# A change to a kernel

A Trainium2 kernel in raw Bass. Each change is traced through the code before it is run; then its result is given, and at the end why.

## The inputs

From the reference program:

~~~python
D_MODEL = 1024
BATCH = 1
SEQ = 512
DEPTH = 1
D_MIX = D_MODEL
D_A = D_MIX // 2
D_B = D_MIX - D_A
HEAD_DIM = 64
N_GROUPS_A = D_A // HEAD_DIM
N_GROUPS_B = D_B // HEAD_DIM
K_SHORT = 3
K_CONFORMER = 31
K_FFN = 3
D_FF = 2816
D_IN = 3 * D_A + 2 * D_B
RMS_EPS = 1e-6
LN_EPS = 1e-5
DEPTH_2 = 2
CHUNK = 64
N_MIXERS = 2
RET_HEADS = 4
RET_DK = D_MODEL // RET_HEADS
RET_DV = 2 * RET_DK
RET_QK = RET_HEADS * RET_DK
RET_VW = RET_HEADS * RET_DV
ROPE_BASE = 10000.0
ATT_HEADS = 16
ATT_DH = D_MODEL // ATT_HEADS
PAST_CHUNKS = 8
BAND_PAST = PAST_CHUNKS * CHUNK
BAND = (PAST_CHUNKS + 1) * CHUNK
MAX_REL = 256
REL_TABLE = MAX_REL + CHUNK
D_FF_2 = 4 * D_MODEL
EPS = 1e-6
_drawn_inputs = setup_inputs
def setup_inputs(seed=0):
    out = dict(first_inputs(seed))
    for name, value in second_inputs(seed + 1).items():
        if name != "x":
            out[name + "_2"] = value
    return out
def setup_inputs(seed=0):
    import zlib
    import numpy as np
    out = dict(_drawn_inputs(seed))
    spreads = {}
    factors = {'ln_b_b': 4.739,
     'ret_gn_g_2': 13.802,
     'att_rel_bias_2': 64.0,
     'mlp_norm_g_2': 4.615,
     'att_w_in_2': 3.485,
     'att_w_out_2': 3.43}
    for name, (base, spread) in spreads.items():
        noise = np.random.default_rng([zlib.crc32(name.encode()), seed]).standard_normal(out[name].shape)
        drawn = base * np.exp(spread * noise) if base else spread * noise
        out[name] = __import__('jax').numpy.asarray(drawn.astype(out[name].dtype))
    for name, factor in factors.items():
        out[name] = (out[name] * factor).astype(out[name].dtype)
    return out
~~~

## The kernel

This version passes the check below. Parts that the changes do not touch are left out, as marked.

~~~python
from contextlib import ExitStack
import concourse.bass as bass
from concourse import mybir
import numpy as np
F32 = mybir.dt.float32
F32R = mybir.dt.float32r
ALU = mybir.AluOpType
ACT = mybir.ActivationFunctionType
P = 128
SEQ = 512
D = 1024
KT = D // P
ST = SEQ // P
# ... lines 14 to 16 left out
TAPS = 31
PADC = TAPS // 2
UPW = SEQ + 2 * PADC
RET_HEADS = 4
ATT_HEADS = 16
# ... lines 22 to 39 left out
FIRST_TAP = [0, 0, TENSOR_TAPS, TENSOR_TAPS]
SQUARES_AFTER = {1: (0,), 3: (1, 2), 5: (3, 4), 7: (5, 6, 7)}
ADDS_AFTER = {3: (1,), 5: (2,), 7: (3, 4, 5, 6, 7)}
CONV_BANK = [5, 4, 5, 4]
X_LOADS = 4
BY_KEY = [0, 640, 1024, 512]
# ... lines 46 to 52 stand in the diff
    g = u - FIRST_TAP_UNIT
    return range(g, min(g + 1, TENSOR_TAPS)) if g >= 0 else range(0)
class Count:
    def __init__(self):
        self.n, self.turn, self.per = 0, None, 0
    def value(self, off=0):
        return self.n + off if self.turn is None else self.turn * self.per + (self.n + off)
    def beyond(self, k):
        return self.turn is not None or self.n > k
class Counts:
    def __init__(self, engine, sems):
        self.engine = engine
        self.of = {s: Count() for s in sems}
        self.block, self.unit = Count(), Count()
        self.latest = None
    def made(self, sem, k=1):
        self.of[sem].n += k
        self.latest = sem
        return k
    def next(self, sem, k=1):
        self.of[sem].n += k
        return self.of[sem].value()
    def now(self, sem):
        return self.of[sem].value()
    def own(self):
        return self.latest, self.of[self.latest].value()
    def repeat(self, turns, body):
        every = [*self.of.values(), self.block, self.unit]
        before = [x.n for x in every]
# ... lines 82 to 92 left out
def build(nc, phases, x_in, w_in, w_out, w_gate, w_up, w_down, ret_w_in, ret_w_out, att_w_in,
# ... lines 94 to 96 left out
    ctx = ExitStack()
    with ctx:
        def sb(name, shape, dt=F32):
            return ctx.enter_context(nc.sbuf_tensor(name, shape, dt))
        x = sb("x", [P, KT, SEQ])
        xh = sb("xh", [P, KT, SEQ], F32R)
        xl = sb("xl", [P, KT, SEQ], F32R)
        hh = sb("hid_hi", [P, KT, SEQ], F32R)
        hl = sb("hid_lo", [P, KT, SEQ], F32R)
        raw = sb("raw", [P, 2, 2048])
        wh = sb("w_hi", [P, 2, 2048], F32R)
        wl = sb("w_lo", [P, 2, 2048], F32R)
        qh = sb("q_hi", [P, 2, SEQ], F32R)
# ... lines 110 to 120 stand in the diff
        ident = sb("ident", [P, P])
# ... lines 122 to 128 stand in the diff
        diag = diag_rows[:, :].rearrange("p (i c) -> p i c", i=ST)
        ms, root, rc, t4 = (cols[:, 4 * k:4 * k + 4] for k in range(4))
        ms2, r1c = cols[:, 16:20], cols[:, 20:24]
        mv = cols[:, 24:32].rearrange("p (i c) -> p i c", c=2)
        mx, nmx, rs, rinv = (cols[:, 32 + 4 * k:36 + 4 * k] for k in range(4))
        bn = cols[:, 48:54]
        def part(at, *shape):
            n = int(np.prod(shape))
            v = work[:, at:at + n]
            return v if len(shape) == 1 else v.rearrange("p (a b) -> p a b", a=shape[0])
        upad, cacc, apad, gbuf, ybuf = (part(0, 4, UPW), part(2168, 4, SEQ), part(4216, 4, SEQ + 2),
                                        part(6272, 2, SEQ), part(7296, 2, SEQ))
        r_sq = gbuf[:, 0, :]
        ln_squares = [apad[:, t, 0:SEQ] for t in range(4)]
        x_squares, ext = part(0, KT, SEQ), work[0:ATT_HEADS, 7296:7936]
        gpad, gconv, gact, hval = part(3072, 2, SEQ + 2), part(4100, 2, SEQ), part(5124, 2, SEQ), part(6148, 2, SEQ)
# ... lines 145 to 151 stand in the diff
            if isinstance(r, int):
                return prm[:, at + r:at + r + 1]
            return prm[:, bass.ds(r + at, 1)]
        sems = []
        def sem(name):
            sems.append(ctx.enter_context(nc.semaphore(name)))
            return sems[-1]
# ... lines 159 to 163 left out
        unit_taken = sem("unit_taken")
        x_added = sem("x_added")
        x_ready = sem("x_ready")
        hid_ready = sem("hid_ready")
        hi_made = sem("hi_made")
# ... lines 169 to 173 left out
        turned = sem("turned")
        scores_done = sem("scores_done")
        mixed_done = sem("mixed_done")
        qk_ready = sem("qk_ready")
        pt_ready = sem("pt_ready")
        p_ready = sem("p_ready")
        s_taken = sem("s_taken")
        o_copied = sem("o_copied")
        dve_step = sem("dve_step")
# ... lines 183 to 191 left out
        out_stored = sem("out_stored")
        ones_set = sem("ones_set")
        u_ready = sem("u_ready")
        taps_made = sem("taps_made")
# ... lines 196 to 202 stand in the diff
            k = phases.index(f) + 1
            if k == len(phases):
                return ("final", "final_norm_g_2", 0)
            return {"ffn": ("norm", "norm_ffn_g", 0), "ret": ("double", "mix_norm_g_2", 0),
                    "mlp0": ("norm", "mlp_norm_g_2", 0), "att": ("norm", "mix_norm_g_2", 8),
                    "mlp1": ("norm", "mlp_norm_g_2", 8)}[phases[k]]
        @block.sync
        def _(sp):
            c = Counts(sp, sems)
            def load(matrix, k0, nk, c0, width):
# ... lines 213 to 215 left out
                dst = raw[:, slot, 0:nk * width].rearrange("p (k c) -> p k c", k=nk)
                rows = slice(k0, k0 + nk) if isinstance(k0, int) else bass.ds(k0, nk)
                wide = slice(c0, c0 + width) if isinstance(c0, int) else bass.ds(c0, width)
                src = matrix.rearrange("(k p) f -> p k f", p=P)[:, rows, wide]
                sp.dma_start(dst, src).then_inc(w_landed[slot], c.made(w_landed[slot], 16))
# ... lines 221 to 281 left out
        def _(pool):
            c = Counts(pool, sems)
            nc.gpsimd.memset(ones[:, :], 1.0).then_inc(ones_set, 1)
            def pair(i):
                for slot in range(2):
                    for half in range(2):
# ... lines 288 to 290 left out
                        nc.gpsimd.tensor_tensor(view[0], view[1], view[2].bitcast(F32), ALU.subtract).then_inc(w_lo, c.made(w_lo))
            c.repeat(n_blocks // 2, pair)
        @block.tensor
        def _(pe):
            c = Counts(pe, sems)
            banks = [4]
            def product(o, a, b, first, last):
                nc.tensor.matmul(o, a[0], b[0], start=first, stop=False, skip_group_check=True)
                nc.tensor.matmul(o, a[0], b[1], start=False, stop=False, skip_group_check=True)
                return nc.tensor.matmul(o, a[1], b[0], start=False, stop=last, skip_group_check=True)
            def weights(slot, width):
                return [t[:, slot, :].rearrange("p (k c) -> p k c", c=width) for t in (wh, wl)]
            def unit8(rhs, nk=KT, fresh=None, slot=None, half=None, ahead=1, between=None):
                slot = c.unit.n // 2 % 2 if slot is None else slot
                half = c.unit.n % 2 if half is None else half
                pe.wait_ge(w_lo, c.unit.value(ahead))
                others = banks[0] - 1 if fresh is None else fresh
                if c.unit.beyond(others):
                    pe.wait_ge(unit_taken, c.unit.value(-others))
                w = weights(slot, 256)
                for k in range(nk):
                    if between and k == nk // 2:
                        between()
                    a = [t[:, k, HALF * half:HALF * (half + 1)] for t in w]
# ... lines 315 to 321 stand in the diff
                w = weights(slot, 512)
# ... lines 323 to 328 stand in the diff
                    mm = product(ps[:, bank, :], a, [t[:, k0 + k, :] for t in rhs], k == 0, k == 3)
                mm.then_inc(unit_done, c.made(unit_done))
                c.unit.n += 1
            def unit_v(lhs):
                slot, half = c.unit.n // 2 % 2, c.unit.n % 2
                pe.wait_ge(w_lo, c.unit.value(2 - half))
                pe.wait_ge(unit_taken, c.unit.value(1 - banks[0]))
                w = weights(slot, 256)
                for m in range(2):
                    s = 2 * half + m
                    for k in range(KT):
                        a = [t[:, k, P * s:P * (s + 1)] for t in lhs]
                        mm = product(ps[:, c.unit.n % banks[0], 256 * m:256 * (m + 1)], a, [t[:, k, :] for t in w],
                                     k == 0, k == KT - 1)
                mm.then_inc(unit_done, c.made(unit_done))
                c.unit.n += 1
            def unit_value(n):
                slot, half = c.unit.n // 2 % 2, c.unit.n % 2
                pe.wait_ge(w_lo, c.unit.value(2 - half))
                if n < 2:
                    pe.wait_ge(unit_taken, c.unit.value(n - 2))
                w = weights(slot, 512)
                for s in (2 * half, 2 * half + 1):
                    for k in range(4):
                        a = [t[:, n // 2 * 4 + k, P * s:P * (s + 1)] for t in X]
                        mm = product(ps[:, s, :], a, [t[:, k, :] for t in w], n < 2 and k == 0, n >= 2 and k == 3)
                mm.then_inc(unit_done, c.made(unit_done))
                c.unit.n += 1
            def column_sums(src, col=0):
                for i in range(ST):
                    mm = nc.tensor.matmul(ps[:, 4, col + i:col + i + 1], src[:, P * i:P * (i + 1)], ones[:, 0:1],
                                          start=True, stop=True, skip_group_check=True)
                return mm
            def stats(second=None):
                pe.wait_ge(stats_in, c.next(stats_in))
                mm = column_sums(ssq)
                if second is not None:
                    mm = column_sums(second, 4)
                mm.then_inc(stats_done, c.made(stats_done))
            def spread():
                pe.wait_ge(stats_in, c.next(stats_in))
                for i in range(ST):
                    mm = nc.tensor.matmul(ps[:, 5, P * i:P * (i + 1)], ones[:, :], diag[:, i, :],
                                          start=True, stop=True, skip_group_check=True)
                mm.then_inc(stats_done, c.made(stats_done))
            X, H = (xh, xl), (hh, hl)
            def unit_pair(rhs, nk=KT, order=None, ready=None, fresh=False, across=False, between=None):
                order = order or list(range(nk))
                late = nk // 2
                for part in (order[:-late], order[-late:]):
                    for n in range(2):
# ... lines 380 to 389 left out
                        for k in part:
# ... lines 391 to 393 left out
                            mm = product(ps[:, (c.unit.n + n) % banks[0], :], a, [t[:, k, :] for t in rhs],
# ... lines 395 to 403 left out
            for f in phases:
# ... lines 405 to 448 left out
                if f == "ret":
                    def head(h, first=False):
# ... lines 451 to 460 left out
                        for j in range(ST):
                            n = SEQ - P * j
                            for t in range(2):
                                mm = product(ps[:, 4 + j, 0:n], [v[:, t, P * j:P * (j + 1)] for v in (kh, kl)],
                                             [v[:, t, P * j:SEQ] for v in (qh, ql)], t == 0, t == 1)
                            mm.then_inc(scores_done, c.made(scores_done))
                        unit_value(3)
                        unit8(X, fresh=1)
                        pe.wait_ge(unit_taken, c.unit.value(-1))
                        pe.wait_ge(pt_ready, c.next(pt_ready, 4))
                        for i in range(ST):
                            if i >= 2:
                                pe.wait_ge(o_copied, c.next(o_copied))
                            for j in range(i + 1):
                                at = BY_KEY[j] + P * (i - j)
                                mm = product(ps[:, 6 + i % 2, :], [v[:, at:at + P] for v in (pth, ptl)],
                                             [v[:, 4 + j, :] for v in (hh, hl)], j == 0, j == i)
                            mm.then_inc(mixed_done, c.made(mixed_done))
# ... lines 479 to 482 left out
                        for j in range(4):
                            for i in range(ST):
                                mm = nc.tensor.transpose(ps[:, 4 + j, P * i:P * (i + 1)],
                                                         o_sb[:, i, P * j:P * (j + 1)], ident[:, :])
                            mm.then_inc(turned, c.made(turned))
# ... lines 488 to 494 left out
                if f in ("mlp0", "mlp1"):
                    def chunk(i, first=False):
                        if first:
                            first_units(order)
                        for _ in range(4 if first else 0, 8):
                            unit8(X)
                        unit_pair(H, ready=hid_ready)
                        for _ in range(6):
                            unit8(H)
# ... lines 504 to 506 left out
                if f == "att":
                    banks[0] = 2
                    def qk_unit(n, between=None):
                        slot0 = (c.unit.n - n) // 2 % 2
# ... lines 511 to 534 stand in the diff
                                for i in range(j, ST):
                                    src = BY_QUERY[i] + P * j
                                    o = BY_KEY[j] - at + P * (i - j)
                                    mm = nc.tensor.transpose(ps[:, bank, o:o + P], probs[:, h % 2, src:src + P], ident[:, :])
# ... lines 539 to 551 stand in the diff
                    qk_unit(2, between=spread)
                    qk_unit(3)
# ... lines 554 to 594 stand in the diff
            stats()
            spread()
        @block.scalar
        def _(act):
# ... lines 599 to 606 left out
            def convert(n=1):
                for _ in range(n):
# ... lines 609 to 616 left out
                    nc.scalar.activation(view[0], view[1], ACT.Copy).then_inc(w_hi, c.made(w_hi))
# ... lines 618 to 624 left out
            def hi_of(dst, src):
                act.wait_ge(to_hi, c.next(to_hi))
                nc.scalar.activation(dst, src, ACT.Copy).then_inc(hi_made, c.made(hi_made))
            def prep(d, place, kind, name, row):
                act.wait_ge(x_added, c.next(x_added))
                if kind == "norm":
                    nc.scalar.activation(xh[:, d, :], x[:, d, :], ACT.Copy, scale=prow(name, row + d)).then_inc(hi_made, c.made(hi_made))
# ... lines 632 to 634 left out
                act.wait_ge(curve_made, c.now(curve_made))
                if kind == "final":
                    nc.scalar.activation(x[:, d, :], x[:, d, :], ACT.Copy, scale=prow(name, row + d)).then_inc(hi_made, c.made(hi_made))
                    return
                nc.scalar.activation(x[:, d, :], x[:, d, :], ACT.Copy, scale=prow("norm_final_g", d)).then_inc(act_step, c.made(act_step))
# ... lines 640 to 655 left out
            def value_hi(dst, c0):
                act.wait_ge(unit_done, c.unit.value(1))
                u, half = c.unit.n, c.unit.n % 2
                for m in range(2):
                    s = 2 * half + m
                    last = nc.scalar.activation(dst[:, s, c0:c0 + 256], ps[:, u % banks[0], 256 * m:256 * (m + 1)],
                                                ACT.Copy, scale=rc[:, s:s + 1])
                last.then_inc(hi_made, c.made(hi_made))
# ... lines 664 to 687 left out
            for f in phases:
# ... lines 689 to 746 left out
                if f == "ret":
                    def head(h, prepare=None):
# ... lines 749 to 754 left out
                        def v_unit(n):
                            act.wait_ge(unit_done, c.next(unit_done))
                            for s in (2 * n - 4, 2 * n - 3) if n >= 2 else ():
                                last = nc.scalar.activation(hh[:, 4 + s, :], ps[:, s, :], ACT.Copy, scale=rc[:, s:s + 1])
                            if n >= 2:
                                last.then_inc(hi_made, c.made(hi_made))
                            c.unit.n += 1
                            if n % 2:
                                convert(2)
# ... lines 764 to 775 left out
                        for i in range(ST):
                            act.wait_ge(mixed_done, c.next(mixed_done))
                            nc.scalar.activation(o_sb[:, i, :], ps[:, 6 + i % 2, :], ACT.Copy).then_inc(o_copied, c.made(o_copied))
                        act.wait_ge(unit_taken, c.unit.value(0))
# ... lines 780 to 793 left out
                if f in ("mlp0", "mlp1"):
# ... lines 795 to 798 left out
                    def chunk(i, prepare=None, first=False):
                        for u in range(8):
                            for _ in range((2, 0, 1, 1, 1, 1, 1, 1)[u] if first else 1):
                                after_unit()
                            hi_of(hh[:, u, :], hval[:, u % 2, :])
# ... lines 804 to 809 left out
                if f == "att":
                    banks[0] = 2
                    make_root()
                    def qk_done(n):
                        act.wait_ge(unit_done, c.next(unit_done))
                        c.unit.n += 1
# ... lines 816 to 829 stand in the diff
                    def exps(h):
                        act.wait_ge(to_curve, c.next(to_curve))
                        for i in range(ST):
                            cut = slice(BY_QUERY[i], BY_QUERY[i] + P * (i + 1))
                            last = nc.scalar.activation(probs[:, h % 2, cut], probs[:, h % 2, cut], ACT.Exp,
                                                        bias=nmx[:, i:i + 1], accum_out=rs[:, i:i + 1])
                        last.then_inc(curve_made, c.made(curve_made))
                        if h + 4 < ATT_HEADS:
                            load_bias(h + 4)
                    def probs_hi():
# ... lines 840 to 881 stand in the diff
            make_root()
        @block.vector
        def _(dve):
            c = Counts(dve, sems)
            V = nc.vector
            banks = [4]
            def bank():
                return ps[:, c.unit.n % banks[0], :]
            def refine(signal=dve_step):
                dve.wait_ge(curve_made, c.next(curve_made))
                V.reciprocal(rc, root).then_inc(dve_step, c.made(dve_step))
                dve.wait_ge(dve_step, c.now(dve_step))
                V.tensor_tensor(t4, rc, rc, ALU.mult).then_inc(dve_step, c.made(dve_step))
                dve.wait_ge(dve_step, c.now(dve_step))
                V.tensor_tensor(t4, t4, ms, ALU.mult).then_inc(dve_step, c.made(dve_step))
                dve.wait_ge(dve_step, c.now(dve_step))
                V.tensor_scalar(t4, t4, -0.5, 1.5, ALU.mult, ALU.add).then_inc(dve_step, c.made(dve_step))
                dve.wait_ge(dve_step, c.now(dve_step))
                V.tensor_tensor(rc, rc, t4, ALU.mult).then_inc(signal, c.made(signal))
                dve.wait_ge(signal, c.now(signal))
            def mean_square(n, eps):
                V.tensor_scalar(ms, ps[:, 4, 0:ST], 1.0 / n, eps, ALU.mult, ALU.add).then_inc(to_curve, c.made(to_curve))
            def diagonals(col, spread=True):
                each = bass.AP(ident[:, :].tensor, ident[:, :].offset, [ident[:, :].ap[0], [0, ST], [1, P]])
                of = bass.AP(col.tensor, col.offset, [col.ap[0], [1, ST], [0, P]])
                V.tensor_tensor(diag, each, of, ALU.mult).then_inc(stats_in, c.made(stats_in))
# ... lines 908 to 914 left out
            def factor():
                spread_factor()
                V.tensor_copy(r_bc[:, :], ps[:, 5, :]).then_inc(dve_step, c.made(dve_step))
                dve.wait_ge(dve_step, c.now(dve_step))
            def input_lo(d, name, row):
                dve.wait_ge(hi_made, c.next(hi_made))
                V.scalar_tensor_tensor(xl[:, d, :], x[:, d, :], prow(name, row + d), xh[:, d, :].bitcast(F32),
                                       ALU.mult, ALU.subtract).then_inc(x_ready, c.made(x_ready))
# ... lines 923 to 948 left out
            def out_units8(prepare=None):
                for d in range(KT):
                    dve.wait_ge(unit_done, c.next(unit_done))
                    signal = x_added if prepare else unit_taken
# ... lines 953 to 1000 left out
            for f in phases:
# ... lines 1002 to 1145 left out
                if f == "ret":
# ... lines 1147 to 1240 left out
                    def refine_root():
# ... lines 1242 to 1249 left out
                        dve.wait_ge(dve_step, c.now(dve_step))
                        V.tensor_tensor(rc2, rc2, ms2, ALU.mult).then_inc(dve_step, c.made(dve_step))
                        dve.wait_ge(dve_step, c.now(dve_step))
                    def v_unit(n):
                        dve.wait_ge(unit_done, c.next(unit_done))
                        dve.wait_ge(hi_made, c.next(hi_made))
                        for s in (2 * n - 4, 2 * n - 3):
                            i = V.scalar_tensor_tensor(hl[:, 4 + s, :], ps[:, s, :], rc[:, s:s + 1], hh[:, 4 + s, :].bitcast(F32),
                                                       ALU.mult, ALU.subtract)
                            if s % 2:
                                i.then_inc(unit_taken, c.made(unit_taken, 3 if n == 2 else 1))
                            else:
                                i.then_inc(dve_step, c.made(dve_step))
                        c.unit.n += 1
# ... lines 1264 to 1267 left out
                if f in ("mlp0", "mlp1"):
                    if f == "mlp0" and "att" in phases:
                        V.memset(bias[0:64, :, 448:512], MASKED).then_inc(dve_step, c.made(dve_step))
                    def chunk(i, prepare=None):
                        for u in range(8):
                            dve.wait_ge(unit_done, c.next(unit_done))
                            h = hval[:, u % 2, :]
                            dve.wait_ge(*c.own())
                            V.scalar_tensor_tensor(h, bank(), 0.0, r_bc[:, :], ALU.max, ALU.mult).then_inc(unit_taken, c.made(unit_taken))
                            dve.wait_ge(unit_taken, c.now(unit_taken))
                            c.unit.n += 1
                            V.tensor_tensor(h, h, h, ALU.mult).then_inc(to_hi, c.made(to_hi))
                            if u:
                                hid_lo(u - 1, hval[:, (u - 1) % 2, :])
                        hid_lo(KT - 1, hval[:, 1, :])
# ... lines 1283 to 1286 left out
                if f == "att":
                    banks[0] = 2
                    factor()
                    def value_lo():
                        dve.wait_ge(unit_done, c.next(unit_done))
                        dve.wait_ge(hi_made, c.next(hi_made))
                        half = c.unit.n % 2
# ... lines 1294 to 1311 stand in the diff
                                dve.wait_ge(scores_done, c.next(scores_done))
# ... lines 1313 to 1320 stand in the diff
                        dve.wait_ge(curve_made, c.next(curve_made))
                        V.reciprocal(rinv, rs).then_inc(dve_step, c.made(dve_step))
                        dve.wait_ge(dve_step, c.now(dve_step))
                        for i in range(ST):
                            cut = slice(BY_QUERY[i], BY_QUERY[i] + P * (i + 1))
                            signal = p_ready if i == ST - 1 else dve_step
                            V.tensor_scalar(probs[:, h % 2, cut], probs[:, h % 2, cut], rinv[:, i:i + 1], None, ALU.mult).then_inc(signal, c.made(signal))
                    def probs_lo():
                        for bk, at, n in TURNED:
# ... lines 1330 to 1340 stand in the diff
                            d = K4_ORDER[2 * n + m]
                            signal = unit_taken if m else dve_step
                            V.tensor_tensor(x[:, d, :], x[:, d, :], ps[:, m, :], ALU.add).then_inc(signal, c.made(signal))
# ... lines 1344 to 1382 stand in the diff
            dve.wait_ge(hi_made, c.next(hi_made, KT))
            spread_factor()
            for n in range(KT):
                V.tensor_tensor(x[:, n, :], x[:, n, :], ps[:, 5, :], ALU.mult).then_inc(out_ready, 1)
PHASES = ["mix", "ffn", "ret", "mlp0", "att", "mlp1"]
WEIGHTS = ["w_in", "w_out", "w_gate", "w_up", "w_down", "ret_w_in_2", "ret_w_out_2", "att_w_in_2",
           "att_rel_bias_2", "att_w_out_2", "mlp_w1_2", "mlp_w2_2"]
def constants():
    half = D // RET_HEADS // 2
# ... lines 1392 to 1394 left out
    log_gamma = np.log1p(-np.exp2(-5.0 - np.arange(RET_HEADS)))
# ... lines 1396 to 1400 left out
def program(nc, a, phases=PHASES):
# ... lines 1402 to 1425 left out
~~~

## The check

Each version is built for the chip and then run in the instruction-level simulator with its race detector on. The run must end, and the outputs must be finite and agree with the reference within bounds. A version can fail by a data race, a semaphore race, a deadlock, NaN or inf, wrong values, a read of memory that it has not written, or a refusal by the build. The simulator fills memory that was never written with NaN and refuses most reads of bytes that still belong to an earlier tile. The race detector takes semaphore waits and drains, with what follows from them, as order. Queue order serves between TensorE's matmuls and transposes, except in the row-tile case below; on another engine it does not order a compute instruction's write after an earlier compute instruction's read, whatever the distance. It also counts as data races, when nothing orders them, two engines on one PSUM bank and 32-partition quadrant, reads included; two matmuls from different row tiles of one tiling mode into one bank and quadrant; and two Pool instructions in which different Q7 cores both read or both write the same 16 partitions, the cores being counted from each operand's start partition. A wait on an engine's compute instruction covers its earlier compute instructions. Most reads of SBUF or PSUM bytes last written under another tensor's name are refused, padding included.

## Change 1, to the kernel above

~~~diff
--- before.py
+++ after.py
@@ -46,7 +46,7 @@
 BY_QUERY = [0, 1024, 128, 512]
 PACKED = 1280
 TURNED = ((4, 0, 512), (5, 512, 512), (6, 1024, 256))
-SCORES = {0: (2, 0), 2: (2, 128), 3: (3, 0), 1: (2, 0)}
+SCORES = {0: (2, 0), 2: (2, 128), 3: (3, 0), 1: (6, 256)}
 K4_ORDER = [0, 2, 1, 3, 4, 6, 5, 7]
 NATURAL = list(range(KT))
 def taps_after(u):
@@ -110,11 +110,9 @@
         ql = sb("q_lo", [P, 2, SEQ], F32R)
         kh = sb("k_hi", [P, 2, SEQ], F32R)
         kl = sb("k_lo", [P, 2, SEQ], F32R)
-        avh = sb("att_v_hi", [P, ST, 256], F32R)
-        avl = sb("att_v_lo", [P, ST, 256], F32R)
+        av = sb("att_v", [P, ST, 512], F32R)
         pth = sb("probs_t_hi", [P, PACKED], F32R)
         ptl = sb("probs_t_lo", [P, PACKED], F32R)
-        work = sb("work", [P, 8448])
         r_bc = sb("r_bc", [P, SEQ])
         ssq = sb("sum_of_squares", [P, SEQ])
         diag_rows = sb("diagonals", [P, SEQ])
@@ -122,7 +120,11 @@
         ones = sb("ones", [P, P])
         prm = sb("prm", [P, N_ROWS])
         cols = sb("cols", [P, 64])
-        tap_w = sb("tap_w", [P, 4, 2, P])
+        with ExitStack() as early:
+            work = early.enter_context(nc.sbuf_tensor("work", [P, 8448], F32))
+            tap_w = early.enter_context(nc.sbuf_tensor("tap_w", [P, 4, 2, P], F32))
+        sb("work_in_attention", [P, 7176])
+        ko = sb("k_odd", [P, 4, SEQ], F32R)
         ps = ctx.enter_context(nc.psum_tensor("ps", [P, 8, SEQ], F32))
         bias_dram = nc.dram_tensor("bias_by_query", (ATT_HEADS, P, SEQ), F32).ap()
         bias_rows = nc.dram_tensor("bias_rows", (ATT_HEADS, EXT), F32).ap()
@@ -145,7 +147,9 @@
         cos, sin, decay = part(0, SEQ), part(512, SEQ), part(1024, RET_HEADS, SEQ)
         sg, o_sb, ptf = part(3072, 4, SEQ), part(5120, ST, SEQ), part(7168, PACKED)
         squares = part(5124, 4, SEQ)
-        bias, probs = part(0, 4, SEQ), part(2048, 2, PACKED)
+        bias, probs, mixed = part(0, 4, SEQ), part(2048, 2, PACKED), [part(4608, SEQ), part(5124, SEQ)]
+        def av_part(s, which):
+            return av[:, s, :].rearrange("p (h c d) -> p h c d", h=4, c=2)[:, :, which, :]
         def prow(name, r):
             at, n = ROWS[name]
             assert r < n if isinstance(r, int) else True
@@ -196,7 +200,12 @@
         taps_done = sem("taps_done")
         conv_done = sem("conv_done")
         act_step = sem("act_step")
+        k_copied = [sem(f"k_copied{t}") for t in range(2)]
+        mix_copied = sem("mix_copied")
+        mix_added = sem("mix_added")
+        mix_ready = sem("mix_ready")
         turned_before_att = 4 * RET_HEADS if "ret" in phases else 0
+        qk_before_att = 2 * RET_HEADS if "ret" in phases else 0
         block = ctx.enter_context(nc.Block())
         n_blocks = sum({"mix": 14, "ffn": 34, "ret": 32, "mlp0": 32, "att": 16, "mlp1": 32}[f] for f in phases)
         def next_prep(f):
@@ -315,7 +324,7 @@
                     mm = product(ps[:, c.unit.n % banks[0], :], a, [t[:, k, :] for t in rhs], k == 0, k == nk - 1)
                 mm.then_inc(unit_done, c.made(unit_done))
                 c.unit.n += 1
-            def unit4(rhs, k0, ready=None, fresh=False, bank0=None):
+            def unit4(rhs, k0, ready=None, fresh=False, bank0=None, last=None):
                 slot, half = c.unit.n // 2 % 2, c.unit.n % 2
                 pe.wait_ge(w_lo, c.unit.value(1))
                 pe.wait_ge(unit_taken, c.unit.value(0 if fresh else -1))
@@ -323,6 +332,8 @@
                 for m, k in [(m, k) for tiles in ((0, 1, 2), (3,)) for m in range(2) for k in tiles]:
                     if ready and m == 0:
                         pe.wait_ge(ready, c.next(ready))
+                    if last and (m, k) == (0, 3):
+                        pe.wait_ge(*last)
                     f = half + 2 * m
                     a = [t[:, k, P * f:P * (f + 1)] for t in w]
                     bank = (2 * half if bank0 is None else bank0) + m
@@ -511,24 +522,31 @@
                         unit8(X, slot=(slot0 + n % 2) % 2, half=n // 2, ahead=(1, 2, 0, 1)[n], between=between)
                     def unit4_narrow(n):
                         unit4(H, 0, fresh=True, bank0=0)
-                    def scores(h, tiles):
-                        if h % 2 == 0 and 0 in tiles:
+                    def scores(h):
+                        if h % 2 == 0:
                             pe.wait_ge(qk_ready, c.next(qk_ready, 2))
-                        t, rows = h % 4 // 2, slice(64 * (h % 2), 64 * (h % 2) + 64)
-                        for i in tiles:
+                            pe.wait_ge(k_copied[h % 4 // 2], 64 * (h // 4 + 1))
+                        t = h % 4 // 2
+                        q = (qh, ql)[h % 2][:, t, :]
+                        k_hi, k_lo = (ko[:, t, :], ko[:, 2 + t, :]) if h % 2 else (kh[:, t, :], kl[:, t, :])
+                        for i in SCORES:
                             bank, at = SCORES[i]
                             n = P * (i + 1)
                             if i == 0 and h:
                                 pe.wait_ge(s_taken, ST * h)
-                            if i == 1:
-                                pe.wait_ge(s_taken, ST * h + 2)
-                            mm = product(ps[:, bank, at:at + n], [v[rows, t, P * i:P * (i + 1)] for v in (qh, ql)],
-                                         [v[rows, t, 0:n] for v in (kh, kl)], True, True)
+                            if i == 1 and h >= 2:
+                                pe.wait_ge(pt_ready, c.next(pt_ready, len(TURNED)))
+                            nc.tensor.matmul(ps[:, bank, at:at + n], q[:, P * i:P * (i + 1)], k_hi[:, 0:n],
+                                             start=True, stop=False, skip_group_check=True)
+                            mm = nc.tensor.matmul(ps[:, bank, at:at + n], q[:, P * i:P * (i + 1)], k_lo[:, 0:n],
+                                                  start=False, stop=True, skip_group_check=True)
                             if i != 0:
                                 mm.then_inc(scores_done, c.made(scores_done))
                     def turn(h):
                         pe.wait_ge(p_ready, c.next(p_ready))
                         for bank, at, n in TURNED:
+                            if bank == SCORES[1][0] and h + 1 < ATT_HEADS:
+                                pe.wait_ge(s_taken, ST * (h + 2))
                             for j in range(ST):
                                 if not at <= BY_KEY[j] < at + n:
                                     continue
@@ -539,13 +557,16 @@
                             mm.then_inc(turned, c.made(turned))
                     def mix(h):
                         if h:
-                            pe.wait_ge(hid_ready, c.next(hid_ready))
-                        pe.wait_ge(pt_ready, c.next(pt_ready, len(TURNED)))
+                            pe.wait_ge(mix_added, h)
+                        if h >= ATT_HEADS - 2:
+                            pe.wait_ge(pt_ready, c.next(pt_ready, len(TURNED)))
                         for j in range(ST):
-                            t = h % 4 // 2
                             n = SEQ - P * j
-                            mm = product(ps[:, 7, P * j:SEQ], [v[:, j, P * t:P * (t + 1)] for v in (avh, avl)],
-                                         [v[:, BY_KEY[j]:BY_KEY[j] + n] for v in (pth, ptl)], j == 0, j == ST - 1)
+                            both = av[:, j, P * (h % 4):P * (h % 4 + 1)]
+                            nc.tensor.matmul(ps[:, 7, P * j:SEQ], both, pth[:, BY_KEY[j]:BY_KEY[j] + n],
+                                             start=j == 0, stop=False, skip_group_check=True)
+                            mm = nc.tensor.matmul(ps[:, 7, P * j:SEQ], both, ptl[:, BY_KEY[j]:BY_KEY[j] + n],
+                                                  start=False, stop=j == ST - 1, skip_group_check=True)
                         mm.then_inc(mixed_done, c.made(mixed_done))
                     banks[0] = 4
                     unit_pair(X, order=order, ready=x_ready, fresh=True, across=True, between=stats)
@@ -554,41 +575,41 @@
                     banks[0] = 2
                     unit_v(X)
                     pe.wait_ge(unit_taken, c.unit.n - 1)
-                    scores(0, SCORES)
+                    scores(0)
                     unit_v(X)
                     v_units = c.unit.n
-                    scores(1, (0, 2, 3))
+                    scores(1)
                     turn(0)
-                    scores(1, (1,))
                     for h in range(1, ATT_HEADS):
                         s, last_group = h % 4, h >= ATT_HEADS - 4
                         if s == 0:
                             qk_unit(3)
+                            unit_v(X)
                             mix(h - 1)
-                            unit_v(X)
-                            scores(h + 1, (0, 2, 3))
+                            scores(h + 1)
                             turn(h)
-                            scores(h + 1, (1,))
+                            continue
+                        if s == 1 and h > 1:
                             unit_v(X)
                             v_units = c.unit.n
-                            continue
                         if last_group:
+                            if h + 1 < ATT_HEADS:
+                                scores(h + 1)
+                            if s == 1:
+                                pe.wait_ge(mix_ready, 8)
                             unit4_narrow(s - 1)
                         else:
                             qk_unit(s - 1)
-                        if h + 1 < ATT_HEADS:
-                            scores(h + 1, (0, 2, 3))
+                            scores(h + 1)
                         if s == 1:
                             pe.wait_ge(unit_taken, v_units)
                         mix(h - 1)
-                        if h + 1 < ATT_HEADS:
-                            scores(h + 1, (1,))
                         turn(h)
                     unit4_narrow(3)
                     mix(ATT_HEADS - 1)
                     banks[0] = 4
-                    pe.wait_ge(hid_ready, c.next(hid_ready, 1))
-                    unit4(H, 4, fresh=True)
+                    pe.wait_ge(mix_ready, ATT_HEADS - 2)
+                    unit4(H, 4, fresh=True, last=(mix_ready, ATT_HEADS))
                     for _ in range(3):
                         unit4(H, 4)
                     order = K4_ORDER
@@ -816,14 +837,24 @@
                         convert((1, 0, 2, 1)[n])
                     def qk_hi(n, later=0):
                         act.wait_ge(unit_taken, c.unit.value(-later))
-                        dst = (qh, kh)[n % 2]
-                        nc.scalar.activation(dst[:, n // 2, :], hval[:, n % 2, :], ACT.Copy).then_inc(hi_made, c.made(hi_made))
+                        even, odd = ((qh, ql), (kh, ko))[n % 2]
+                        nc.scalar.activation(even[0:64, n // 2, :], hval[0:64, n % 2, :], ACT.Copy)
+                        nc.scalar.activation(odd[64:P, n // 2, :], hval[64:P, n % 2, :], ACT.Copy).then_inc(hi_made, c.made(hi_made))
+                    def copy_k(t):
+                        act.wait_ge(qk_ready, c.next(qk_ready, 2))
+                        for a, b in ((kh[0:64, t, :], kh[64:P, t, :]), (kl[0:64, t, :], kl[64:P, t, :]),
+                                     (ko[64:P, t, :], ko[0:64, t, :]), (ko[64:P, 2 + t, :], ko[0:64, 2 + t, :])):
+                            act.dma_start(b.bitcast(F32), a.bitcast(F32)).then_inc(k_copied[t], 16)
                     def qk_unit(n):
                         qk_hi(n, -1)
                         qk_done(n)
                     def v_unit(n):
-                        value_hi(avh, 0)
                         act.wait_ge(unit_done, c.next(unit_done))
+                        for m in range(2):
+                            s = 2 * n + m
+                            each = ps[:, c.unit.n % banks[0], 256 * m:256 * (m + 1)].rearrange("p (h d) -> p h d", h=4)
+                            last = nc.scalar.activation(av_part(s, 0), each, ACT.Copy, scale=rc[:, s:s + 1])
+                        last.then_inc(hi_made, c.made(hi_made))
                         c.unit.n += 1
                         if n:
                             convert(2)
@@ -840,42 +871,60 @@
                         for bank, at, n in TURNED:
                             act.wait_ge(turned, c.next(turned))
                             nc.scalar.activation(pth[:, at:at + n], ps[:, bank, 0:n], ACT.Copy).then_inc(hi_made, c.made(hi_made))
+                    def mixed_copy(h):
+                        act.wait_ge(mixed_done, c.next(mixed_done))
+                        if h >= 2:
+                            act.wait_ge(mix_ready, h - 1)
+                        nc.scalar.activation(mixed[h % 2][64:P, :], ps[64:P, 7, :], ACT.Copy).then_inc(mix_copied, 1)
                     def mixed_hi(h):
                         rows = slice(64 * (h % 2), 64 * (h % 2) + 64)
-                        act.wait_ge(mixed_done, c.next(mixed_done))
-                        nc.scalar.activation(hh[rows, h // 2, :], ps[rows, 7, :], ACT.Copy).then_inc(hi_made, c.made(hi_made))
+                        act.wait_ge(mix_added, h + 1)
+                        nc.scalar.activation(hh[rows, h // 2, :], mixed[h % 2][rows, :], ACT.Copy).then_inc(hi_made, c.made(hi_made))
                     qk_done(0)
                     qk_done(1)
                     qk_hi(0, 1)
                     qk_hi(1)
+                    c.of[qk_ready].n = qk_before_att
                     for n in (2, 3):
                         qk_done(n)
+                        if n == 3:
+                            copy_k(0)
                         qk_hi(n)
                     c.of[turned].n = turned_before_att
                     v_unit(0)
+                    copy_k(1)
                     exps(0)
                     v_unit(1)
+                    exps(1)
                     probs_hi()
-                    exps(1)
                     for h in range(1, ATT_HEADS):
                         s, last_group = h % 4, h >= ATT_HEADS - 4
                         if s == 0:
                             qk_unit(3)
+                            mixed_copy(h - 1)
+                            v_unit(0)
+                            exps(h + 1)
+                            copy_k(1)
+                            probs_hi()
                             mixed_hi(h - 1)
-                            v_unit(0)
-                            probs_hi()
-                            exps(h + 1)
+                            continue
+                        if s == 1 and h > 1:
                             v_unit(1)
-                            continue
                         if last_group:
+                            if h + 1 < ATT_HEADS:
+                                exps(h + 1)
                             after_unit()
+                            mixed_copy(h - 1)
                         else:
                             qk_unit(s - 1)
+                            mixed_copy(h - 1)
+                            exps(h + 1)
+                            if s == 2:
+                                copy_k(0)
+                        probs_hi()
                         mixed_hi(h - 1)
-                        if h + 1 < ATT_HEADS:
-                            exps(h + 1)
-                        probs_hi()
                     after_unit()
+                    mixed_copy(ATT_HEADS - 1)
                     mixed_hi(ATT_HEADS - 1)
                     banks[0] = 4
                     out_units4(nxt)
@@ -1294,18 +1343,26 @@
                         for m in range(2):
                             s = 2 * half + m
                             signal = unit_taken if m else dve_step
-                            V.scalar_tensor_tensor(avl[:, s, :], bank()[:, 256 * m:256 * (m + 1)], rc[:, s:s + 1],
-                                                        avh[:, s, :].bitcast(F32), ALU.mult, ALU.subtract).then_inc(signal, c.made(signal))
+                            each = bank()[:, 256 * m:256 * (m + 1)].rearrange("p (h d) -> p h d", h=4)
+                            V.scalar_tensor_tensor(av_part(s, 1), each, rc[:, s:s + 1], av_part(s, 0).bitcast(F32),
+                                                   ALU.mult, ALU.subtract).then_inc(signal, c.made(signal))
                         c.unit.n += 1
-                    def qk_unit(n):
-                        hi, lo = ((qh, ql), (kh, kl))[n % 2]
+                    def qk_taken(n):
                         scaled(hval[:, n % 2, :], scale=0.125 if n % 2 == 0 else 1.0)
+                    def qk_lo(n):
                         dve.wait_ge(hi_made, c.next(hi_made))
-                        dve.wait_ge(*c.own())
-                        V.tensor_tensor(lo[:, n // 2, :], hval[:, n % 2, :], hi[:, n // 2, :].bitcast(F32), ALU.subtract).then_inc(qk_ready, c.made(qk_ready))
-                    def maxima(h, tiles=SCORES):
+                        dve.wait_ge(unit_taken, c.now(unit_taken))
+                        t, low, high = n // 2, slice(0, 64), slice(64, P)
+                        if n % 2 == 0:
+                            pairs = ((low, qh[high, t, :], qh[low, t, :]), (high, ql[low, t, :], ql[high, t, :]))
+                        else:
+                            pairs = ((low, kl[low, t, :], kh[low, t, :]), (high, ko[high, 2 + t, :], ko[high, t, :]))
+                        for rows, lo, hi in pairs:
+                            signal = qk_ready if rows is high else dve_step
+                            V.tensor_tensor(lo, hval[rows, n % 2, :], hi.bitcast(F32), ALU.subtract).then_inc(signal, c.made(signal))
+                    def maxima(h):
                         dve.wait_ge(bias_landed[h % 4], 32 * (h // 4 + 1))
-                        for i in tiles:
+                        for i in SCORES:
                             bk, at = SCORES[i]
                             n = P * (i + 1)
                             if i != 2:
@@ -1313,8 +1370,6 @@
                             V.tensor_tensor_reduce(probs[:, h % 2, BY_QUERY[i]:BY_QUERY[i] + n], ps[:, bk, at:at + n],
                                                         bias[:, h % 4, SEQ - n:SEQ], 1.0, MASKED, ALU.add, ALU.max,
                                                         mx[:, i:i + 1]).then_inc(s_taken, c.made(s_taken))
-                        if 1 not in tiles:
-                            return
                         dve.wait_ge(*c.own())
                         V.tensor_scalar(nmx, mx, -1.0, None, ALU.mult).then_inc(to_curve, c.made(to_curve))
                     def normalise(h):
@@ -1330,11 +1385,16 @@
                             dve.wait_ge(hi_made, c.next(hi_made))
                             cut = slice(at, at + n)
                             V.tensor_tensor(ptl[:, cut], ps[:, bk, 0:n], pth[:, cut].bitcast(F32), ALU.subtract).then_inc(pt_ready, c.made(pt_ready))
+                    def mixed_add(h):
+                        rows = slice(64 * (h % 2), 64 * (h % 2) + 64)
+                        dve.wait_ge(mix_copied, h + 1)
+                        V.tensor_tensor(mixed[h % 2][rows, :], ps[0:64, 7, :], mixed[h % 2][64:P, :], ALU.add).then_inc(mix_added, 1)
                     def mixed_lo(h):
                         rows = slice(64 * (h % 2), 64 * (h % 2) + 64)
                         dve.wait_ge(hi_made, c.next(hi_made))
-                        V.tensor_tensor(hl[rows, h // 2, :], ps[rows, 7, :], hh[rows, h // 2, :].bitcast(F32),
-                                             ALU.subtract).then_inc(hid_ready, c.made(hid_ready))
+                        dve.wait_ge(mix_added, h + 1)
+                        V.tensor_tensor(hl[rows, h // 2, :], mixed[h % 2][rows, :], hh[rows, h // 2, :].bitcast(F32),
+                                             ALU.subtract).then_inc(mix_ready, 1)
                     def out_narrow(n):
                         dve.wait_ge(unit_done, c.next(unit_done))
                         for m in range(2):
@@ -1344,39 +1404,46 @@
                         c.unit.n += 1
                     banks[0] = 4
                     for n in range(4):
-                        qk_unit(n)
+                        qk_taken(n)
+                        qk_lo(n)
                     banks[0] = 2
                     value_lo()
                     maxima(0)
                     normalise(0)
                     value_lo()
                     maxima(1)
+                    normalise(1)
                     probs_lo()
-                    normalise(1)
                     for h in range(1, ATT_HEADS):
                         s, last_group = h % 4, h >= ATT_HEADS - 4
                         if s == 0:
-                            qk_unit(3)
-                            mixed_lo(h - 1)
+                            qk_taken(3)
+                            qk_lo(3)
+                            mixed_add(h - 1)
                             value_lo()
                             maxima(h + 1)
+                            normalise(h + 1)
                             probs_lo()
+                            mixed_lo(h - 1)
+                            continue
+                        if s == 1 and h > 1:
+                            value_lo()
+                        if last_group:
+                            if h + 1 < ATT_HEADS:
+                                maxima(h + 1)
+                                normalise(h + 1)
+                            out_narrow(s - 1)
+                            mixed_add(h - 1)
+                        else:
+                            qk_taken(s - 1)
+                            maxima(h + 1)
+                            mixed_add(h - 1)
+                            qk_lo(s - 1)
                             normalise(h + 1)
-                            value_lo()
-                            continue
-                        if last_group:
-                            out_narrow(s - 1)
-                        else:
-                            qk_unit(s - 1)
-                        if h + 1 < ATT_HEADS:
-                            maxima(h + 1, (0, 2, 3))
+                        probs_lo()
                         mixed_lo(h - 1)
-                        if h + 1 < ATT_HEADS:
-                            maxima(h + 1, (1,))
-                        probs_lo()
-                        if h + 1 < ATT_HEADS:
-                            normalise(h + 1)
                     out_narrow(3)
+                    mixed_add(ATT_HEADS - 1)
                     mixed_lo(ATT_HEADS - 1)
                     banks[0] = 4
                     out_units4(nxt)
~~~

### Trace

1. Hunks in order.
- `SCORES`: tile 1 moves from bank 2 to bank 6, columns 256..512.
- Allocation: `av` replaces `avh`/`avl`; `work` and `tap_w` are freed early; `work_in_attention` and `ko` lie over them.
- Views: `mixed` at 4608 and 5124, and `av_part`.
- New semaphores `k_copied`, `mix_copied`, `mix_added`, `mix_ready`; base `qk_before_att`.
- `unit4`: extra `last` wait.
- PE: `scores` in two matmuls over stacked hi/lo, `turn` with an `s_taken` wait, `mix` with `mix_added` and a conditional `pt_ready`, new head schedule.
- ACT: split `qk_hi`, `copy_k` by DMA, strided `v_unit`, `mixed_copy`, `mixed_hi`, new order.
- DVE: `qk_taken`/`qk_lo`, whole `maxima`, `mixed_add`, `mixed_lo`, new order.

2. Space. `avh`+`avl` took 2*4*256 = 2048 floats and `av` takes 4*512 = 2048. `work`+`tap_w` is 8448+1024 = 9472 floats; `work_in_attention`+`ko` is 7176+2048 = 9224. The peak does not grow.

3. Does `ko` lie over live bytes? It covers floats 7176..9224. In attention and later, the printed `work` views are `bias` to 2048, `probs` to 4608, `mixed` 4608..5120 and 5124..5636, and `squares` and `hval` to 7172. None passes 7176. `ptf` and `tap_w` belong to earlier phases. All of `ko` is written before use: rows 64.. by ACT and DVE, rows 0..63 by DMA. This is clear on the printed lines.

4. Arithmetic of the scores. For an even head, `qh` low holds hi, and `qh[high] = hval[low] - qh[low]` holds lo. `kh` and `kl` are duplicated into rows 64... The two matmuls give (q_hi+q_lo)·k_hi and (q_hi+q_lo)·k_lo. For an odd head, `ql` is lo/hi and `ko` has the odd head's K on both halves. Both SBUF inputs of each subtraction start in the same quadrant, so the values and operands are sound.

5. DMA copies. `copy_k(t)` waits for two `qk_ready`, which follow DVE's `hi_made` waits and so cover ACT's writes. Four copies of 16 make 64 per group, and PE waits for `64 * (h // 4 + 1)`, the full sum. Group 1, t=0: made at h=1,2, copied at h=2, used by `scores(4)` at h=3. For t=1: made at h=3,4, copied at h=4, used by `scores(6)` at h=5. The `qk_ready` total of retention stands in left-out lines, so the base 8 cannot be confirmed here.

6. Bank 6 between the scores and the transposes. `scores(1)` waits for `s_taken` ≥ 4, so tile 1 of head 0 has been read. `turn(0)` on bank 6 waits for `s_taken` ≥ 8. `scores(2)` tile 1 waits for three `pt_ready`, so turn 0's readers are finished. At the end, `turn(15)` waits for `p_ready`, and normalise 15 follows maxima 15. The bank is guarded throughout.

7. The `pt_ready` wait used to sit in every `mix`. Now it is `if i == 1 and h >= 2:` in `scores`, and `if h >= ATT_HEADS - 2:` in `mix`. Count: `scores(k)` takes the three increments of turn k-2. `mix(m)` reads `pth`/`ptl` of turn m, hence needs `scores(m+2)` ahead of it on PE.
- h=1: `scores(2)` (turn 0), then `mix(0)`. Good.
- h=2: `scores(3)` (turn 1), `mix(1)`. Good.
- h=3: `scores(4)` (turn 2), `mix(2)`, `turn(3)`. Good.
- h=4, s=0: `qk_unit(3)`, `unit_v(X)`, `mix(3)`, and only then `scores(5)`, which holds the wait for turn 3.
- h=14: `scores(15)` (turn 13), `mix(13)`. Good; `mix(14)` and `mix(15)` wait for themselves.

So `mix(3)`, `mix(7)` and `mix(11)` have no direct wait for their probabilities.

8. Does another wait before `mix(3)` cover it? Each one on PE at h=4 is tested.
- `pe.wait_ge(mix_added, h)` with 3: `mixed_add(2)` on DVE at h=3, which stands before `probs_lo()` of turn 3. Not a cover.
- `qk_unit(3)` is unit U. It waits for `unit_taken` ≥ U-1, an earlier unit.
- `unit_v` at count U+1 waits for `unit_taken` ≥ U, which is `qk_taken(2)`, the first DVE action of h=3 and also before `probs_lo()`.
- `w_lo`: the V block needs the fifth and sixth conversions of the group. `convert((1, 0, 2, 1)[n])` fits a lead of four: unit 0 frees place for the fifth, unit 2 for the sixth and seventh, unit 3 for the eighth. The sixth is therefore issued in `qk_done(2)` at h=3, before ACT's `probs_hi()` for turn 3. The starting lead is in left-out lines, but this pattern and the two slots of two halves give it.

None of these covers ACT's write `pth[:, at:at + n]` or DVE's write `ptl[:, cut]`.

9. Does PE order help? `turn(3)` is before `mix(3)` on PE, but the writes in question are by ACT and DVE after `turned`. The Trainium skill's big-picture page says the engines run in parallel and synchronise only by semaphores. PE reads `pth` and `ptl` at `mix(3)` unordered with those writes: a read after write with nothing between.

10. Remaining places. `av`: ACT does `mixed_copy(3)` (wait `mixed_done`) before `v_unit(0)`, and DVE does `mixed_add(3)` before `value_lo()`, so the old values survive `mix(3)`; `unit_taken` ≥ `v_units` guards `mix(4)`. Bank 7: `mix(h)` waits for `mix_added` ≥ h, after both readers. The `mixed` buffers: `mixed_copy(h)` waits for `mix_ready` ≥ h-1, after `mixed_lo(h-2)`.

11. Deadlock at h=4: ACT goes `qk_unit(3)`, `mixed_copy(3)`, `v_unit(0)`, `exps(5)`, `copy_k(1)`, `probs_hi`; DVE goes taken, lo, add, value, maxima, normalise, `probs_lo`. The `hi_made` orders match (qk, value, probs, mixed). At h=13, `mix_ready` ≥ 8 was reached at `mixed_lo(7)`. No cycle appears.

12. Weighing. The missing `pt_ready` wait ahead of `mix(3)` is an ordering gap on every schedule, and the detector counts it whatever the timing. Stale `pth`/`ptl` would be a wrong-value follow-up, but the race is met first. The forecast is a data race on `pth`/`ptl` between ACT/DVE writes and PE reads.

Verdict before the run: it fails with a data race (chance of passing: 7 in 100).

### Result

The version failed with a data race.

~~~text
RaceCondition: Single-core race (core 0)
READ(probs_t_hi) without proper synchronization with prior op WRITE(probs_t_hi) which is Activation instruction #652, but this READ is only synchronized with Activation instructions through #645.
Prior Instruction I-10382 : ACT Activation wait:S[turned]>=26 out=[dt.float32r@probs_t_hi_set:[[1280, 128], [1, 512]]] in=[dt.float32@ps_set+2048:[[4096, 128], [1, 512]], 0, 1, 0] func=ActivationFunctionType.Copy  update:S[hi_made]++1
Current Instruction I-6568 :  PE Matmult wait:S[mix_added]>=3 out=[dt.float32@ps_set+3584:[[4096, 128], [1, 512]]] in=[dt.float32r@probs_t_hi_set:[[1280, 128], [1, 512]], dt.float32r@att_v_set+384:[[2048, 128], [1, 128]]] start_tensor_calc=True stop_tensor_calc=False tile_size=(128, 128) tile_position=(0, 0) 
~~~

## Trying a fix

Steps 7 and 8 found this fault: `mix(3)` lacks a `pt_ready` wait. The Matmult waiting for `mix_added` >= 3 is it; its read of `probs_t_hi` reaches only Activation #645, short of #652. This repair makes `mix(3)`, `mix(7)` and `mix(11)` take their three increments and keeps `scores(5)`, `scores(9)` and `scores(13)` from taking them again.

~~~diff
--- before.py
+++ after.py
@@ -535,5 +535,5 @@
                             if i == 0 and h:
                                 pe.wait_ge(s_taken, ST * h)
-                            if i == 1 and h >= 2:
+                            if i == 1 and h >= 2 and h % 4 != 1:
                                 pe.wait_ge(pt_ready, c.next(pt_ready, len(TURNED)))
                             nc.tensor.matmul(ps[:, bank, at:at + n], q[:, P * i:P * (i + 1)], k_hi[:, 0:n],
@@ -559,5 +559,5 @@
                         if h:
                             pe.wait_ge(mix_added, h)
-                        if h >= ATT_HEADS - 2:
+                        if h % 4 == 3 or h >= ATT_HEADS - 2:
                             pe.wait_ge(pt_ready, c.next(pt_ready, len(TURNED)))
                         for j in range(ST):
~~~

`pt_ready` follows DVE's wait for `hi_made`, so it covers both `pth` and `ptl`. Each of the 16 turns is still counted once: 11 in `scores`, 5 in `mix`. Turn 3's readers need nothing that PE issues after `mix(3)`, so no cycle arises. Bank 6 stays guarded, since `mix(3)` precedes `scores(5)` on PE. The remaining risk is a later fault that this race hid, or a count resting on left-out lines. Chance of passing: 87 in 100.

The patched version passed the check.

The patch cures the fault. The pass shows that, with the waits of `mix(3)`, `mix(7)` and `mix(11)` in place, the checked run ends with no race, deadlock or wrong values; it was not run on a chip. No run tested `mix(7)` and `mix(11)` apart from `mix(3)`. The change stays whole, and PE gives up starting these three products before the writes they need. No further place to mend shows in the printed lines.

## Why change 1 failed

The deciding rule is in the Trainium skill's architecture page: engines run in parallel and only semaphores order them. Before the change every `mix` waited for its own three `pt_ready` increments, whatever branch issued it, and that protected these reads. The same missing order exists on a chip, where `mix` could read old probabilities; not run there.

The trace in hindsight. Step 7 decided it, by counting which turn each `scores` wait covers, and it holds. The part of step 8 on `w_lo` rested on left-out lines, as it said; the message settles that no such wait covers the ACT write. The `qk_ready` base of step 5 stays unseen, but the patched version keeps it at 8 and passes. No second fault showed.

To carry over. When a wait is moved from a consumer to another instruction that usually precedes it, list every branch of the loop and check that in each one the moved wait, or another that covers the same writes, still comes before the consumer for that same head. If two places then need the same increments, advance the running count only once for them, at the earlier place in each branch, or compare against absolute counts.
